# A change to a kernel

A Trainium2 kernel in raw Bass. Each change is traced through the code before it is run; then its result is given, and at the end why.

## The inputs

From the reference program:

~~~python
D_MODEL = 1024
BATCH = 1
SEQ = 512
DEPTH = 1
EPS = 1e-6
A_HEAD_DIM = 64
A_HEADS_PER_GROUP = 4
A_GROUPS = ((128, 1), (512, 4), (2048, 16))
A_HEADS = A_HEADS_PER_GROUP * len(A_GROUPS)
A_WIDTH = A_HEADS * A_HEAD_DIM
A_OUT = A_HEADS_PER_GROUP * A_HEAD_DIM
A_ROT_DIM = A_HEAD_DIM // 4
A_ROPE_THETA = 500000.0
B_HEADS = 8
B_NOPE = 64
B_ROPE = 32
B_QK = B_NOPE + B_ROPE
B_V = 64
B_Q_RANK = 512
B_KV_RANK = 256
B_ROPE_THETA = 10000.0
B_BLOCK = 128
B_OUT = B_HEADS * B_V
D_FF = 4 * D_MODEL
IN_A = 3 * A_WIDTH
IN_B = B_Q_RANK + B_KV_RANK + B_ROPE
IN_G = 2 * D_MODEL
IN_TOTAL = IN_A + IN_B + IN_G
CHUNK = 64
Q_BLOCK = 128
NEG_BIG = -1e30
EXP_CLIP = 60.0
D_MIX = D_MODEL
N_MIXERS = 4
GROUP_W = D_MIX // N_MIXERS
S5_CH = 16
S5_GROUPS = GROUP_W // S5_CH
S5_STATE = 64
S5_DT_MIN = 1e-3
S5_DT_MAX = 1e-1
HG_HEADS = 4
HG_DH = GROUP_W // HG_HEADS
FOX_HEADS = 4
FOX_DH = GROUP_W // FOX_HEADS
ML_HEADS = 4
ML_DH = GROUP_W // ML_HEADS
ML_CONV = 4
F32 = jnp.float32
def setup_inputs(seed=0):
    out = dict(first_inputs(seed))
    for name, value in second_inputs(seed + 1).items():
        if name != "x":
            out[name + "_2"] = value
    return out
def setup_inputs(seed=0):
    import zlib
    import numpy as np
    out = dict(_drawn_inputs(seed))
    spreads = {}
    factors = {'b_gate': 7.981,
     's5_lambda_re_2': 64.0,
     's5_c_re_2': 2.726,
     'mix_gain_2': 5.301,
     'ln_mix_pre_2': 3.481,
     'ln_mix_post_2': 4.694,
     'ln_ffn_pre_2': 4.369,
     'ln_ffn_post_2': 22.994,
     's5_b_re_2': 2.791,
     's5_b_im_2': 2.947,
     's5_c_im_2': 5.696}
    for name, (base, spread) in spreads.items():
        noise = np.random.default_rng([zlib.crc32(name.encode()), seed]).standard_normal(out[name].shape)
        drawn = base * np.exp(spread * noise) if base else spread * noise
        out[name] = jnp.asarray(drawn.astype(out[name].dtype))
    for name, factor in factors.items():
        out[name] = (out[name] * factor).astype(out[name].dtype)
    return out
~~~

## The kernel

This version passes the check below. Parts that the changes do not touch are left out, as marked.

~~~python
from contextlib import ExitStack
import numpy as np
import concourse.bass as bass
from concourse import mybir
ALU = mybir.AluOpType
ACT = mybir.ActivationFunctionType
AX = mybir.AxisListType
F32 = mybir.dt.float32
BF16 = mybir.dt.bfloat16
F32R = mybir.dt.float32r
P = 128
S = 512
T = S // P
# ... lines 14 to 17 left out
DH = 64
# ... lines 19 to 43 left out
        self.sem = sem
        self.base = 0
class Kernel:
    pass
class Split:
    def __init__(self, hi, lo):
        self.hi, self.lo = hi, lo
    def __getitem__(self, at):
        return Split(self.hi[at], self.lo[at])
def plain(x):
    return x.bitcast(F32)
def allocate(nc, ctx, d):
# ... lines 56 to 79 left out
    k.pb = [ctx.enter_context(nc.psum_tensor(f"bank{i}", [P, 512], F32)) for i in range(8)]
# ... lines 81 to 97 left out
class Piece:
    def __init__(self, src, at=0, per=1, row=0):
        self.src, self.at, self.per, self.row = src, at, per, row
# ... lines 101 to 107 left out
    before = k.chunks[g - SLOTS].landed if g >= SLOTS else 0
    k.chunks.append(Weights(pieces, before))
def columns_of(d, name, chunks, per, width, a, b, beside=None):
    out = []
    for i, c in enumerate(chunks):
        src = d[name][c].rearrange("p (k w) -> p k w", k=per)[:, :, a:b]
        out.append(Piece(src, i * per * (b - a), per) if beside is None else Piece(src, beside * (b - a), per, 2 * (b - a)))
# ... lines 115 to 118 left out
def issue_chunks(k, eng, upto):
    upto = min(upto, len(k.chunks))
    for g in range(k.issued, upto):
# ... lines 122 to 124 left out
        for p in k.chunks[g].pieces:
            if p.row:
                dst = k.raw[:, g % SLOTS, 0:p.per * p.row].rearrange("p (k w) -> p k w", k=p.per)
                dst = dst[:, :, p.at:p.at + p.src.shape[2]]
            elif p.per > 1:
                n = p.per * p.src.shape[2]
                dst = k.raw[:, g % SLOTS, p.at:p.at + n].rearrange("p (k w) -> p k w", k=p.per)
# ... lines 132 to 135 left out
def split_hi(k, act, upto):
    upto = min(upto, len(k.chunks))
    for g in range(k.hi_next, upto):
# ... lines 139 to 143 left out
        k.nc.scalar.copy(k.ring.hi[:, g % SLOTS, 0:n], k.raw[:, g % SLOTS, 0:n]).then_inc(k.w_hi.sem, 1)
    k.hi_next = max(k.hi_next, upto)
def split_lo(k, dve, upto):
    upto = min(upto, len(k.chunks))
    for g in range(k.lo_next, upto):
        n = k.chunks[g].n
        dve.wait_ge(k.w_hi.sem, g + 1)
        k.nc.vector.tensor_tensor(k.ring.lo[:, g % SLOTS, 0:n], k.raw[:, g % SLOTS, 0:n],
                                  plain(k.ring.hi[:, g % SLOTS, 0:n]), ALU.subtract).then_inc(k.w_split.sem, 1)
# ... lines 153 to 157 left out
def products(k, out, pairs, first, last):
    n = 0
    for a, b in pairs:
        for x, y in ((a.hi, b.hi), (a.hi, b.lo), (a.lo, b.hi)):
            mm = k.nc.tensor.matmul(out, x, y, start=first and n == 0, stop=last and n == 3 * len(pairs) - 1)
            n += 1
    return mm
# ... lines 165 to 182 left out
class Opening:
    def __init__(self, k, at):
        self.k = k
        self.gain = k.sb("op_gain", at[0], [P, D])
        self.xn = k.sb("op_xn", at[1], [P, 2, D])
        self.junk = k.sb("op_junk", at[2], [P, D])
# ... lines 189 to 208 left out
    def turn(self, pe, t):
        k = self.k
        if t >= 2:
            pe.wait_ge(self.low.sem, self.low.base + 2 * (t - 2) + 2)
        pe.wait_ge(self.scaled.sem, self.scaled.base + t + 1)
        for f in range(KD):
            mm = k.nc.tensor.transpose(self.banks(t)[f // 4][:, f % 4 * P:f % 4 * P + P],
                                       self.xn[:, t % 2, f * P:(f + 1) * P], k.ident[:, :])
            if f % 4 == 3:
                mm.then_inc(self.turned.sem, 1)
    def pe(self, pe, t):
        k = self.k
        if t == 0:
            pe.wait_ge(self.cols_in.sem, 16)
            pe.wait_ge(self.ident_in.sem, 16)
            for f in range(KD):
                mm = k.nc.tensor.transpose(k.pb[f // 4][:, f % 4 * P:f % 4 * P + P],
                                           col(k, "mix_pre", f).to_broadcast([P, P]), k.ident[:, :])
                if f % 4 == 3:
                    mm.then_inc(self.spread.sem, 1)
            self.turn(pe, 0)
        if t + 1 < T:
            self.turn(pe, t + 1)
        if t == 0:
            pe.wait_ge(self.gained.sem, 2)
        pe.wait_ge(self.low.sem, self.low.base + 2 * t + 2)
    def act(self, act):
# ... lines 236 to 238 left out
        def square(t):
# ... lines 240 to 242 left out
            nc.scalar.activation(self.junk[:, :], k.h[:, t, :], ACT.Square, scale=1.0 / 32,
                                 accum_out=self.ms[:, t:t + 1]).then_inc(self.sumsq.sem, 1)
        def high_part(t):
            for c in range(2):
                act.wait_ge(self.turned.sem, self.turned.base + 2 * t + c + 1)
                nc.scalar.copy(k.xT.hi[:, 4 * c:4 * c + 4, t * P:(t + 1) * P],
# ... lines 249 to 267 left out
    def dve(self, dve):
# ... lines 269 to 272 left out
        def scale(t):
# ... lines 274 to 278 left out
        def low_part(t):
            for c in range(2):
                dve.wait_ge(self.high.sem, self.high.base + 2 * t + c + 1)
                v.tensor_tensor(k.xT.lo[:, 4 * c:4 * c + 4, t * P:(t + 1) * P],
                                self.banks(t)[c][:, :].rearrange("p (f e) -> p f e", f=4),
                                plain(k.xT.hi[:, 4 * c:4 * c + 4, t * P:(t + 1) * P]),
# ... lines 285 to 288 left out
        scale(0)
        mean(1)
        scale(1)
        mean(2)
        low_part(0)
        scale(2)
# ... lines 295 to 297 left out
        scale(3)
# ... lines 299 to 306 left out
def stage_norm_T(k, tag, src, width, gain, dst, xn_kb, arrive=None, sync=None):
# ... lines 308 to 313 left out
    with nc.Block() as block:
# ... lines 315 to 319 left out
        def _(act):
# ... lines 321 to 325 left out
            for f in range(kt):
                act.wait_ge(turned.sem, turned.base + f + 1)
                nc.scalar.mul(dst.hi[:, f, :], k.pb[f % 4][:, :], col(k, gain, f)).then_inc(ev_act.sem, 1)
# ... lines 329 to 333 left out
        def _(dve):
# ... lines 335 to 341 left out
            for f in range(kt):
                dve.wait_ge(ev_act.sem, ev_act.base + f + 1)
                nc.vector.scalar_tensor_tensor(out=dst.lo[:, f, :], in0=k.pb[f % 4][:, :], scalar=col(k, gain, f),
                                               in1=plain(dst.hi[:, f, :]), op0=ALU.mult,
# ... lines 346 to 373 left out
def stage_gemm(k, steps, evac, owner=None, act_each=None, dve_each=None, dve_tail=None, pool=None,
# ... lines 375 to 393 left out
    with nc.Block() as block:
# ... lines 395 to 403 left out
        def _(pe):
            seen = set()
            for i, (g, j, out, pairs, first, last) in enumerate(steps):
# ... lines 407 to 417 left out
                mm = products(k, out, pairs, first, last)
                if last:
                    mm.then_inc(done.sem, 1)
                elif i in marks:
                    mm.then_inc(k.w_used.sem, 1)
# ... lines 423 to 474 left out
    free_act.base, free_dve.base = a, v
# ... lines 476 to 481 left out
class Beside:
# ... lines 483 to 494 left out
    def pe(self, pe, r):
        for u in self.span(r, len(self.units)):
            i, half = self.units[u]
            g, j, out, pairs, _, _ = self.steps[i]
            wait_chunk(self.k, pe, g)
            if half == 0 and j >= 2:
                pe.wait_ge(self.free.sem, self.free.base + j - 1)
            n = len(pairs) // 2
            mm = products(self.k, out, pairs[half * n:half * n + n], half == 0, half == 1)
            if half:
                mm.then_inc(self.done.sem, 1)
# ... lines 506 to 513 left out
            act.wait_ge(self.done.sem, self.done.base + j + 1)
            self.evac(act, j, out).then_inc(self.free.sem, 1)
            if i % 2:
                split_hi(self.k, act, min(self.steps[i][0] + 1 + LEAD, self.end + LEAD))
    def dve(self, dve, r):
        if r == 0:
            split_lo(self.k, dve, self.first + LEAD)
            return
        for i in self.tiles(r - 1):
            if i % 2:
                split_lo(self.k, dve, min(self.steps[i][0] + 1 + LEAD, self.end + LEAD))
# ... lines 525 to 531 stand in the diff
        k.sig(n) for n in ("att_scored", "att_negmax", "att_exp", "att_turned", "att_ptT_act", "att_ptT_dve",
                           "att_mixed", "att_out"))
    k.att_n += 1
    probs = k.sb(f"probs{k.att_n}", bufs_kb, [P, 2, 512])
    probsT = k.sb(f"probsT{k.att_n}", bufs_kb + 4, [P, 2, 512])
    ns = max(len(b["segs"]) for b in batches)
    mx = k.sb(f"mx{k.att_n}", bufs_kb + 8, [P, nb, ns])
    nm = k.sb(f"nm{k.att_n}", bufs_kb + 8.5, [P, nb, ns])
    ls = k.sb(f"ls{k.att_n}", bufs_kb + 9, [P, nb, ns])
    li = k.sb(f"li{k.att_n}", bufs_kb + 9.5, [P, nb, ns])
    chain = k.sig("dve_chain")
# ... lines 543 to 548 stand in the diff
            if beside is not None:
                beside.sync(sp)
        @block.tensor
        def _(pe):
            def scores(i):
                b = batches[i]
                if i >= 2:
                    pe.wait_ge(expd.sem, expd.base + i - 1)
                for (c0, c1), parts in zip(b["segs"], b["scores"]):
                    for m, (a, r, lo, hi, *row) in enumerate(parts):
                        at = dict(tile_position=(row[0], 0)) if row else {}
# ... lines 560 to 565 stand in the diff
                if i >= 2:
                    ev = (ev_act, ev_dve)[i % 2]
                    pe.wait_ge(ev.sem, ev.base + i // 2)
                for c in range(0, width(b), P):
                    mm = nc.tensor.transpose(k.pb[2 + i % 2][:, c:c + P], probs[:, i % 2, c:c + P], k.ident[:, :])
                mm.then_inc(turned.sem, 1)
            def mix(i):
                b = batches[i]
                ev = (ev_act, ev_dve)[i % 2]
                pe.wait_ge(ev.sem, ev.base + i // 2 + 1)
                if i >= 2:
                    pe.wait_ge(out_free.sem, out_free.base + i - 1)
                for n, ((c0, c1), vs) in enumerate(zip(b["segs"], b["values"])):
                    for m, v in enumerate(vs):
                        mm = nc.tensor.matmul(k.pb[4 + i % 2][:, n * DH:(n + 1) * DH],
# ... lines 581 to 587 stand in the diff
                        beside.pe(pe, i)
                if 1 <= i <= nb:
                    turn(i - 1)
                if i >= 2:
                    mix(i - 2)
        def evac(who, eng, i):
            w = width(batches[i])
            eng.wait_ge(turned.sem, turned.base + i + 1)
            if i >= 2:
                eng.wait_ge(mixed.sem, mixed.base + i - 1)
            copy_out(k, who, probsT[:, i % 2, 0:w], k.pb[2 + i % 2][:, 0:w]).then_inc(
                (ev_act if who == "act" else ev_dve).sem, 1)
        @block.scalar
        def _(act):
            for i in range(nb + 1):
                if i < nb:
                    b = batches[i]
                    act.wait_ge(negmax.sem, negmax.base + i + 1)
# ... lines 606 to 612 stand in the diff
                if i >= 1 and (i - 1) % 2 == 0:
                    evac("act", act, i - 1)
                if beside is not None:
                    beside.act(act, i)
            if lse is not None:
                act.wait_ge(expd.sem, expd.base + nb)
                nc.scalar.activation(mx[:, :, :], ls[:, :, :], ACT.Ln).then_inc(chain_act.sem, 1)
        @block.vector
        def _(dve):
# ... lines 622 to 643 stand in the diff
                    link(nc.vector.reciprocal(li[:, j, 0:m], ls[:, j, 0:m]))
                    dve.wait_ge(mixed.sem, mixed.base + j + 1)
                    if m == 1:
                        nc.vector.tensor_scalar(b["out"], k.pb[4 + j % 2][:, 0:DH], li[:, j, 0:1], None,
                                                ALU.mult).then_inc(out_free.sem, 1)
                    else:
                        nc.vector.tensor_tensor(
                            b["out"], k.pb[4 + j % 2][:, 0:m * DH].rearrange("p (m e) -> p m e", m=m),
                            li[:, j, 0:m].unsqueeze(2).to_broadcast([P, m, DH]), ALU.mult).then_inc(out_free.sem, 1)
            if lse is not None:
                dve.wait_ge(chain_act.sem, chain_act.base + 1)
                for dst, i, n in lse:
                    nc.vector.tensor_tensor(dst, mx[:, i, 0:n], nm[:, i, 0:n], ALU.subtract)
                chain_act.base += 1
    for s in (scored, negmax, expd, turned, mixed, out_free):
        s.base += nb
    ev_act.base += (nb + 1) // 2
    ev_dve.base += nb // 2
    if beside is not None:
        beside.close()
def turned_as(bank, m, form=0):
    if form < 0:
        return bank[0:m, 0:-form * T].rearrange("p (t e) -> p t e", t=T)
    return bank[0:m, :].rearrange("p (a c) -> p c a", c=form) if form else bank[0:m, :]
def stage_turn(k, items, before=None, sync=None):
# ... lines 669 to 678 left out
    with nc.Block() as block:
# ... lines 680 to 684 left out
        def _(dve):
            if before is not None:
                before(dve).then_inc(fed.sem, 1)
            for j, (_, m, dst, gain, *form) in enumerate(items):
                src = turned_as(k.pb[j % 4], m, *form)
                if isinstance(dst, Split):
                    dve.wait_ge(ev_act.sem, a0 + j + 1)
                    nc.vector.scalar_tensor_tensor(out=dst.lo, in0=src, scalar=1.0 if gain is None else gain,
                                                   in1=plain(dst.hi), op0=ALU.mult,
# ... lines 694 to 698 left out
        def _(act):
            for j, (_, m, dst, gain, *form) in enumerate(items):
                src = turned_as(k.pb[j % 4], m, *form)
                if isinstance(dst, Split):
                    act.wait_ge(turned.sem, turned.base + j + 1)
                    nc.scalar.mul(dst.hi, src, 1.0 if gain is None else gain).then_inc(ev_act.sem, 1)
# ... lines 705 to 720 left out
    ev_act.base, ev_dve.base = a, v
# ... lines 722 to 730 left out
class Closing:
    def __init__(self, k, tag, g, lhs, phases, gain_name, at, pre=None, part=None, needs=None, out=None, aside=None):
# ... lines 733 to 736 left out
        self.gain = k.sb(f"cl_gain_{tag}", at[0], [P, D])
        self.z = k.sb(f"cl_z_{tag}", at[1], [P, D])
        self.junk = k.sb(f"cl_junk_{tag}", at[2], [P, D])
        if pre is not None:
            self.gain2 = k.sb(f"cl_gain2_{tag}", at[3], [P, D])
            self.xn = k.sb(f"cl_xn_{tag}", at[4], [P, 2, D])
# ... lines 743 to 747 left out
    def bank(self, t, c):
        return self.k.pb[4 * c + t]
# ... lines 750 to 761 left out
    def sync(self, sp, after=None):
# ... lines 763 to 782 left out
    def pe(self, pe, held=None):
        k, nc = self.k, self.k.nc
        def product(p, t, c, start, stop):
            g = self.first + 2 * p + c
            return products(k, self.bank(t, c)[:, :], [(self.lhs(f, t), slot(k, g, i * 512, i * 512 + 512))
                                                       for i, f in enumerate(self.phases[p])], start, stop)
        def turn(t):
            for f in range(KD):
                if f % 4 == 0:
                    pe.wait_ge(self.xs.sem, self.xs.base + 2 * t + f // 4 + 1)
                mm = nc.tensor.transpose(self.bank(t, f // 4)[:, f % 4 * P:f % 4 * P + P],
                                         self.xn[:, t % 2, f * P:(f + 1) * P], k.ident[:, :])
                if f % 4 == 3:
                    mm.then_inc(self.turned.sem, 1)
        last = len(self.phases) - 1
        for p in range(last):
            for c in range(2):
                wait_chunk(k, pe, self.first + 2 * p + c)
                if (p, c) in self.needs:
                    pe.wait_ge(*self.needs[p, c])
                for t in range(T):
                    if p == 0 and held:
                        pe.wait_ge(*held[4 * c + t])
                    mm = product(p, t, c, p == 0, False)
                mm.then_inc(k.w_used.sem, 1)
        for c in range(2):
            wait_chunk(k, pe, self.first + 2 * last + c)
        if (last, 0) in self.needs:
            pe.wait_ge(*self.needs[last, 0])
        for t in range(T):
            for c in range(2):
                product(last, t, c, last == 0, True).then_inc(self.done.sem, 1)
                if self.pre is not None and t >= 2 and c == 0:
                    turn(t - 2)
        if self.pre is not None:
            turn(2)
            if self.aside is not None:
                pe.wait_ge(self.low.sem, self.low.base + 2)
                self.aside.turn(pe, self.bank(0, 0))
            turn(3)
    def square_y(self, act, t, c):
        nc, x = self.k.nc, 2 * t + c
        if self.part is None:
# ... lines 826 to 829 left out
            src = self.bank(t, c)[:, :]
# ... lines 831 to 836 left out
        nc.scalar.activation(self.junk[:, self.cols(c)], src, ACT.Square, scale=1.0 / 32,
                             accum_out=self.ms[:, x:x + 1]).then_inc(self.sq_y.sem, 1)
    def square_h(self, act, t):
        for c in range(2):
# ... lines 841 to 843 left out
            self.k.nc.scalar.activation(self.junk[:, self.cols(c)], self.k.h[:, t, self.cols(c)], ACT.Square, scale=1.0 / 32,
                                        accum_out=self.ms[:, x:x + 1]).then_inc(self.sq_h.sem, 1)
    def high_part(self, act, t):
        for c in range(2):
            act.wait_ge(self.turned.sem, self.turned.base + 2 * t + c + 1)
            self.k.nc.scalar.copy(self.k.xT.hi[:, 4 * c:4 * c + 4, t * P:(t + 1) * P],
                                  self.bank(t, c)[:, :].rearrange("p (f e) -> p f e", f=4)).then_inc(self.high.sem, 1)
# ... lines 851 to 855 left out
    def act(self, act):
# ... lines 857 to 873 left out
        if norm:
            self.high_part(act, 3)
            if self.aside is not None:
                self.aside.keep(act, self.bank(0, 0))
# ... lines 878 to 893 left out
    def dve(self, dve):
# ... lines 895 to 897 left out
        def take(t, c):
            x = 2 * t + c
            if self.part is None:
# ... lines 901 to 906 left out
                v.tensor_tensor(self.z[:, self.cols(c)], self.bank(t, c)[:, :], self.gain[:, self.cols(c)],
                                ALU.mult).then_inc(self.scaled.sem, 1)
            else:
                dve.wait_ge(self.done.sem, self.done.base + x + 1)
                y = self.part[:, t, self.cols(c)]
                v.tensor_tensor(y, y, self.bank(t, c)[:, :], ALU.add).then_inc(self.taken.sem, 1)
# ... lines 913 to 915 left out
        def scale(t, c):
# ... lines 917 to 936 left out
        def low_part(t):
            for c in range(2):
                dve.wait_ge(self.high.sem, self.high.base + 2 * t + c + 1)
                hi = plain(k.xT.hi[:, 4 * c:4 * c + 4, t * P:(t + 1) * P])
                v.tensor_tensor(k.xT.lo[:, 4 * c:4 * c + 4, t * P:(t + 1) * P],
                                self.bank(t, c)[:, :].rearrange("p (f e) -> p f e", f=4), hi,
                                ALU.subtract).then_inc(self.low.sem, 1)
        if self.aside is not None:
            self.aside.scale(dve)
# ... lines 946 to 950 left out
        for t in range(T):
            if self.part is not None:
                take(t, 1)
                scale(t, 0)
# ... lines 955 to 958 left out
            else:
                scale(t, 1)
# ... lines 961 to 1004 left out
def gemm(k, g, kt, per, tiles, j, banks=range(8)):
    steps = []
    for k0 in range(0, kt, per):
        k1 = min(k0 + per, kt)
        for n, (m, cols, lhs, rhs, (c0, width, row)) in enumerate(tiles):
            pairs = []
            for f in range(k0, k1):
                w = slot(k, g, (f - k0) * row + c0, (f - k0) * row + c0 + width)
# ... lines 1013 to 1016 left out
def token_tiles(lhs, cols, row):
    return [(P, n, lambda f, t=t, perm=perm: lhs(perm, f, t), None, (c0, n, row)) for c0, n, perm in cols for t in range(T)]
def feature_tiles(rhs, cols, row, m=P):
    return [(m, S, None, lambda f: rhs[:, f, :], (c0, m, row)) for c0 in cols]
FULL_DEPTH = ((0, 1, 2, 3), (4, 5, 6, 7))
FFN2_DEPTH = ((0, 1, 2, 3), (8, 9), (4, 5, 6, 7))
def first_block(k):
# ... lines 1024 to 1055 left out
    qkT = lambda grp, f, lo: qk[lo:lo + DH, grp, :, f * P:(f + 1) * P]
# ... lines 1057 to 1067 left out
    batches, lse = [], []
    for grp in range(3):
        for h in range(A_HEADS):
            lo = DH * (h % 2)
            q, kk = qkT(grp, h // 2, lo), qkT(grp, 2 + h // 2, lo)
            if grp:
                mask = (k.mask_d4, k.mask_d16)[grp - 1]
                batches.append(dict(
                    segs=[(t * P, (t + 1) * P) for t in range(T)],
                    scores=[[(q[:, t, :], kk[:, t, :], t * P, (t + 1) * P),
# ... lines 1078 to 1080 left out
                lse.append((oA[:, grp, :, 256 + h], len(batches) - 1, T))
            else:
                for t in range(T):
# ... lines 1084 to 1086 left out
                    batches.append(dict(
                        segs=[(0, w)],
                        scores=[[(q[:, t, :], kk[:, a:b, :], 0, w),
# ... lines 1090 to 1092 left out
                    lse.append((oA[:, grp, t, 256 + h:257 + h], len(batches) - 1, 1))
# ... lines 1094 to 1099 left out
    stage_attention(k, batches, DH ** -0.5, 185, lse, Beside(k, steps, evac_gates, len(batches)))
# ... lines 1101 to 1150 left out
    batches = []
    for t in range(T):
        for h in range(B_HEADS):
            batches.append(dict(
                segs=[(0, S)], scores=[[(qTb[0:96, h, t * P:(t + 1) * P], kTb[0:96, h, :], 0, S)]],
                values=[[vB[:, u, h, :] for u in range(T)]], out=oB[:, t, h * DH:(h + 1) * DH]))
    stage_attention(k, batches, B_QK ** -0.5, 185)
# ... lines 1158 to 1169 left out
    def low(dve, f):
        dve.wait_ge(high.sem, high.base + f + 1)
        return nc.vector.tensor_tensor(mixT.lo[:, f, :], ga[:, f, :], plain(mixT.hi[:, f, :]), ALU.subtract)
# ... lines 1173 to 1184 left out
    def split_sum(act, j):
        if j < 2 * KD:
            nc.scalar.activation(gates[:, j, :], gates[:, j, :], ACT.Sigmoid).then_inc(gate_made.sem, 1)
        for f in (j - KD - 2,) if j < 2 * KD else (KD - 2, KD - 1):
            if f >= 0:
                act.wait_ge(summed.sem, summed.base + f + 1)
                nc.scalar.copy(mixT.hi[:, f, :], ga[:, f, :]).then_inc(high.sem, 1)
# ... lines 1192 to 1228 left out
    def evac_ff(who, eng, j, ps):
# ... lines 1230 to 1233 left out
        if who == "act":
# ... lines 1235 to 1238 left out
            return nc.scalar.activation(hid.hi[:, f, :], r[:, n % 2, :], ACT.Square)
        nc.vector.tensor_tensor(r2[:, n % 2, :], r[:, n % 2, :], r[:, n % 2, :], ALU.mult).then_inc(rr.sem, 1)
        eng.wait_ge(rr.sem, rr.base + n + 1)
        return nc.vector.tensor_tensor(hid.lo[:, f, :], r2[:, n % 2, :], plain(hid.hi[:, f, :]), ALU.subtract)
# ... lines 1243 to 1259 left out
def stage_combine(k, oA):
# ... lines 1261 to 1268 left out
    with nc.Block() as block:
# ... lines 1270 to 1294 left out
        def _(act):
            act.wait_ge(done.sem, 3)
            nc.scalar.activation(w3[:, :, :, :], w3[:, :, :, :], ACT.Exp).then_inc(done.sem, 1)
    return oc
def second_block(k, out):
    nc, g = k.nc, k.g
    fm = k.sb("fm", 104, [P, 14, S])
    grow = k.sb("grow", 132, [P, 3, S])
    tm = k.sb("tm", 138, [P, 5, T, 256])
    k.fm, k.grow, k.tm = fm, grow, tm
# ... lines 1305 to 1356 left out
    def high_part(act, j):
        if j < len(tile) and tile[j][0] == "up":
            act.wait_ge(taken.sem, b_taken + j + 1)
            nc.scalar.copy(hid.hi[:, tile[j][2], :], full[:, tile[j][1] % 2, :]).then_inc(high.sem, 1)
    def low_part(dve, j):
        if j and tile[j - 1][0] == "up":
# ... lines 1363 to 1365 left out
            nc.vector.tensor_tensor(hid.lo[:, f, :], full[:, n % 2, :], plain(hid.hi[:, f, :]),
# ... lines 1367 to 1370 left out
def s5_poles(k):
# ... lines 1372 to 1376 left out
    def by_act(act):
        a.activation(DT, col(k, "log_dt", 0, 8), ACT.Exp).then_inc(hand.sem, 1)
        act.wait_ge(hand.sem, 2)
        a.activation(MAG, MAG, ACT.Exp).then_inc(hand.sem, 1)
# ... lines 1381 to 1420 left out
class S5Inputs:
# ... lines 1422 to 1435 left out
    def scale(self, dve):
# ... lines 1437 to 1449 left out
    def turn(self, pe, bank):
        k = self.k
        pe.wait_ge(self.scaled.sem, self.scaled.base)
        for c in range(2):
            for jj in range(2):
                x = k.nc.tensor.transpose(bank[:, (2 * c + jj) * P:(2 * c + jj + 1) * P],
                                          self.bb[:, c, 4 * jj:4 * jj + 4, :].rearrange("p j c -> p (j c)"),
                                          k.ident[:, :])
        x.then_inc(self.turned.sem, 1)
    def keep(self, act, bank):
        act.wait_ge(self.turned.sem, self.turned.base + 1)
        self.k.nc.scalar.copy(self.bT[:, :, :, :].rearrange("p c j e -> p (c j e)"), bank[:, :])
# ... lines 1462 to 1493 left out
def stage_proj2(k, g):
    nc = k.nc
    fm, grow, tm = k.fm, k.grow, k.tm
# ... lines 1497 to 1501 left out
    uT = fm[:, 0:2, :]
# ... lines 1503 to 1523 left out
    def copy(act, j):
        ps = outs[j]
        if j < j_tm:
# ... lines 1527 to 1532 left out
            if FOX_Q <= f < FOX_Q + 2:
                return nc.scalar.mul(fm[:, f, :], ps, DH ** -0.5)
            return nc.scalar.copy(fm[:, f, :], ps)
# ... lines 1536 to 1538 left out
        at = 2 if i == 0 else 0
        return nc.scalar.copy(tm[:, at:at + 2, t, :], ps.rearrange("p (m e) -> p m e", m=2))
    with nc.Block() as block:
# ... lines 1542 to 1545 left out
        def _(pe):
            def inject(n):
# ... lines 1548 to 1552 left out
                for c in range(2):
                    mm = nc.tensor.matmul(k.pb[4 + c][:, :], bT[q:q + 32, c, n // 4, :], uT[q:q + 32, n // 4, :],
                                          start=True, stop=True, tile_position=(q, 0))
                mm.then_inc(bu.sem, 1)
            def project(n):
                q = 32 * (n % 4)
                pe.wait_ge(prod.sem, prod.base + n + 1)
                nc.tensor.matmul(k.pb[6 + n // 4][q:q + 32, :], cT[:, 0, n, :], bufs[n % 2][:, 0, :], start=True,
                                 stop=False, tile_position=(0, q), skip_group_check=True)
                nc.tensor.matmul(k.pb[6 + n // 4][q:q + 32, :], cT[:, 2, n, :], ei[:, n, :], start=False,
                                 stop=True, tile_position=(0, q), skip_group_check=True).then_inc(out_done.sem, 1)
            seen = set()
            for i, (c, j, out, pairs, start, last) in enumerate(steps):
# ... lines 1566 to 1575 left out
                mm = products(k, out, pairs, start, last)
                if last:
                    mm.then_inc(done.sem, 1)
                elif i in marks:
                    mm.then_inc(k.w_used.sem, 1)
# ... lines 1581 to 1638 left out
def stage_s5_gelu(k, yS, g):
# ... lines 1640 to 1649 left out
    with nc.Block() as block:
# ... lines 1651 to 1655 left out
        def _(dve):
# ... lines 1657 to 1664 left out
            v.tensor_tensor(gs.lo[:, :, :], gT[:, :, :], plain(gs.hi[:, :, :]), ALU.subtract).then_inc(hand.sem, 1)
# ... lines 1666 to 1671 left out
        def _(act):
            act.wait_ge(hand.sem, hand.base + 1)
            nc.scalar.activation(t1[:, :, :], t1[:, :, :], ACT.Sigmoid,
                                 scale=2.0 * float(np.sqrt(2.0 / np.pi))).then_inc(hand.sem, 1)
            act.wait_ge(hand.sem, hand.base + 3)
            nc.scalar.copy(gs.hi[:, :, :], gT[:, :, :]).then_inc(hand.sem, 1)
# ... lines 1678 to 1682 left out
        def _(pe):
# ... lines 1684 to 1688 left out
            for t in range(T):
                for f in range(2):
                    c = (t % 2) * 256 + f * P
                    mm = nc.tensor.transpose(k.pb[4 + t // 2][:, c:c + P], gT[:, f, t * P:(t + 1) * P], k.ident[:, :])
                mm.then_inc(turned.sem, 1)
# ... lines 1694 to 1697 left out
def stage_gate_rows(k):
# ... lines 1699 to 1712 left out
    with nc.Block() as block:
        @block.sync
        def _(sp):
            sp.wait_ge(split.sem, split.base + 2)
            sp.wait_ge(ones.sem, ones.base + 3)
            for dst, row, i in ((k.f_left, 0, 0), (k.f_right, 2, 1), (k.m_row, 0, 2)):
                for p in range(2):
                    sp.dma_start(plain(dst[row + p::32, :]), plain(parts[i][0:4, p, :])).then_inc(moved.sem, 16)
        @block.scalar
        def _(act):
            act.wait_ge(hand.sem, hand.base + 1)
            nc.scalar.activation(e[0:4, :, :], e[0:4, :, :], ACT.Exp).then_inc(hand.sem, 1)
# ... lines 1725 to 1727 left out
            nc.scalar.activation(k.mcol[:, :, :].rearrange("p t h -> p (t h)"), k.pb[1][:, 0:16], ACT.Exp)
        @block.vector
        def _(dve):
# ... lines 1731 to 1740 left out
            R = [rows[0:4, i, :] for i in range(5)]
# ... lines 1742 to 1750 left out
            for i, row in enumerate((0, 1, 3)):
                x = v.tensor_copy(parts[i][0:4, 0, :], R[row])
            x.then_inc(split.sem, 1)
            dve.wait_ge(split.sem, split.base + 1)
            for i, row in enumerate((0, 1, 3)):
                x = v.tensor_tensor(parts[i][0:4, 1, :], R[row], plain(parts[i][0:4, 0, :]), ALU.subtract)
# ... lines 1757 to 1764 left out
        def _(pe):
            pe.wait_ge(hand.sem, hand.base + 4)
            for t in range(T):
                nc.tensor.transpose(k.pb[0][:, 4 * t:4 * t + 4], rows[0:4, 2, t * P:(t + 1) * P], k.ident[0:4, 0:4])
                mm = nc.tensor.transpose(k.pb[1][:, 4 * t:4 * t + 4], rows[0:4, 4, t * P:(t + 1) * P],
                                         k.ident[0:4, 0:4])
            mm.then_inc(hand.sem, 1)
# ... lines 1772 to 1775 left out
class Convolution:
    def __init__(self, k):
        self.k = k
        k.conv = k.sb("conv", 32, [P, 4, S])
        self.cs = k.sb("convs", 40, [P, 4, S])
        self.summed, self.sigmoid = k.sig("conv_summed"), k.sig("conv_sigmoid")
    def sync(self, sp):
        pass
    def pe(self, pe, r):
        pass
    def act(self, act, r):
        if r == 5:
            for f in range(4):
                act.wait_ge(self.summed.sem, self.summed.base + f + 1)
                self.k.nc.scalar.activation(self.cs[:, f, :], self.k.conv[:, f, :],
                                            ACT.Sigmoid).then_inc(self.sigmoid.sem, 1)
    def dve(self, dve, r):
        k, v, cv = self.k, self.k.nc.vector, self.k.conv
        if r < 4:
            link = Chain(dve, k.sig("dve_chain"))
            x = k.fm[:, 10 + r, :]
            link(v.tensor_scalar(cv[:, r, :], x, col(k, "conv_w", 4 * r + 3), None, ALU.mult))
            for i in (1, 2):
                link(v.scalar_tensor_tensor(out=cv[:, r, i:], in0=x[:, 0:S - i],
                                            scalar=col(k, "conv_w", 4 * r + 3 - i), in1=cv[:, r, i:],
                                            op0=ALU.mult, op1=ALU.add))
            v.scalar_tensor_tensor(out=cv[:, r, 3:], in0=x[:, 0:S - 3], scalar=col(k, "conv_w", 4 * r),
                                   in1=cv[:, r, 3:], op0=ALU.mult, op1=ALU.add).then_inc(self.summed.sem, 1)
        elif 8 <= r < 12:
            f = r - 8
            dve.wait_ge(self.sigmoid.sem, self.sigmoid.base + f + 1)
            v.scalar_tensor_tensor(out=cv[:, f, :], in0=self.cs[:, f, :], scalar=1.0 if f < 2 else DH ** -0.5,
                                   in1=cv[:, f, :], op0=ALU.mult, op1=ALU.mult)
    def close(self):
        self.summed.base += 4
# ... lines 1811 to 1820 stand in the diff
                scores=[[(q[:, t * P:w], kk[:, 0:w], 0, w),
                         (k.f_left[32 * h:32 * h + 4, t * P:w], k.f_right[32 * h:32 * h + 4, 0:w], 0, w, 32 * h),
# ... lines 1823 to 1829 stand in the diff
    v1 = k.sb("v_one", 158, [P, T, 4, DH + 1])
    chain = k.sig("dve_chain")
    v1_made = k.sig("v_one_made")
    decay = k.sb("ml_decay", 163, [P, 2, S])
    pT = k.sb("ml_pT", 190.5, [P, 2, T, S])
    nb = 16
    dm, qk, ex, pp, mixed, outd = (k.sig(x) for x in ("ml_logs", "ml_scores", "ml_decay", "ml_probs", "ml_mixed", "ml_out"))
    dn = k.sb("ml_den", 167.125, [P, 3, T])
    with nc.Block() as block:
        @block.tensor
        def _(pe):
            def scores(b):
                h, u = divmod(b, T)
                lo = DH * (h % 2)
                c0 = u * P
                if b >= 2:
                    pe.wait_ge(ex.sem, ex.base + b - 1)
                nc.tensor.matmul(k.pb[b % 2][:, c0:S], k.f_right[32 * h:32 * h + 2, 0:P],
                                 k.m_row[32 * h:32 * h + 2, c0:S], start=True, stop=False,
                                 tile_position=(32 * h, 0), skip_group_check=True)
                nc.tensor.matmul(k.pb[b % 2][:, c0:c0 + P], k.identb[:, :], k.mask_col[:, :], start=False,
                                 stop=True, skip_group_check=True).then_inc(dm.sem, 1)
                if b >= 2:
                    pe.wait_ge(pp.sem, pp.base + b - 1)
                nc.tensor.matmul(k.pb[2 + b % 2][:, c0:S], cv[lo:lo + DH, 2 + h // 2, c0:c0 + P],
                                 cv[lo:lo + DH, h // 2, c0:S], start=True, stop=True).then_inc(qk.sem, 1)
            def mix(h):
                pe.wait_ge(pp.sem, pp.base + 4 * h + 4)
                if h == 0:
                    pe.wait_ge(v1_made.sem, v1_made.base + 2)
                if h >= 2:
                    pe.wait_ge(outd.sem, outd.base + h - 1)
                for t in range(T):
                    for u in range(t + 1):
                        mm = nc.tensor.matmul(k.pb[4 + h % 2][:, t * 65:t * 65 + 65], pT[:, h % 2, u, t * P:(t + 1) * P],
                                              v1[:, u, h, :], start=u == 0, stop=u == t, skip_group_check=True)
                mm.then_inc(mixed.sem, 1)
            for h in range(5):
                if h < 4:
                    for u in range(T):
                        scores(4 * h + u)
                if h >= 1:
                    mix(h - 1)
        @block.scalar
        def _(act):
            for b in range(nb):
# ... lines 1876 to 1880 left out
                nc.scalar.activation(decay[:, b % 2, u * P:S], k.pb[b % 2][:, u * P:S], ACT.Exp,
                                     bias=k.acol[:, u, h:h + 1]).then_inc(ex.sem, 1)
        @block.vector
        def _(dve):
# ... lines 1885 to 1899 left out
            for b in range(nb):
# ... lines 1901 to 1911 left out
    for s in (dm, qk, ex, pp):
        s.base += nb
# ... lines 1914 to 1917 left out
class HgrnGates:
    def __init__(self, k):
# ... lines 1920 to 1922 left out
        self.kk = k.sb("hg_k", 168, [P, 2, S])
        self.rst = k.sb("hg_reset", 178.5, [P, 2, S])
        self.X = k.sb("hg_x", 182.5, [P, 2, 2, S])
        self.lbt = k.sb("hg_lbt", 206.5, [P, 4, 2])
        self.hand = k.sig("hg_hand")
    def act(self, act, r):
        k, X, lbt, hand, a = self.k, self.X, self.lbt, self.hand, self.k.nc.scalar
        z = k.fm[:, 4:6, :]
        if r == 3:
            link = Chain(act, k.sig("act_chain"))
            act.wait_ge(hand.sem, hand.base + 1)
            a.activation(lbt[:, 0, :], lbt[:, 0, :], ACT.Exp)
            link(a.activation(X[:, 0], X[:, 0], ACT.Exp))
            a.activation(X[:, 0], X[:, 0], ACT.Ln, bias=1.0)
            a.activation(X[:, 1], X[:, 1], ACT.Exp).then_inc(hand.sem, 1)
        elif r == 7:
            act.wait_ge(hand.sem, hand.base + 3)
            a.activation(X[:, 1], X[:, 1], ACT.Ln, bias=1.0)
            a.activation(self.kk[:, :, :], z, ACT.Sigmoid, scale=-1.0).then_inc(hand.sem, 1)
    def dve(self, dve, r):
        k, X, lf, lbt, rst, hand, v = self.k, self.X, self.lf, self.lbt, self.rst, self.hand, self.k.nc.vector
        link = Chain(dve, k.sig("dve_chain"))
        z = k.fm[:, 4:6, :]
        if r == 1:
            lb = col(k, "hg_lb", 0, 2)
            v.tensor_tensor(lbt[:, 0, :], lb, lb, ALU.subtract)
            v.tensor_scalar(X[:, 1], z, -1.0, 60.0, ALU.mult, ALU.min)
            v.tensor_scalar(lf[:, :, :], z, 0.0, None, ALU.min)
            link(v.tensor_scalar(X[:, 0], z, -1.0, None, ALU.mult))
            v.tensor_tensor(X[:, 0], X[:, 0], z, ALU.min).then_inc(hand.sem, 1)
        elif r == 5:
# ... lines 1954 to 1959 left out
            link(v.tensor_tensor(lf[:, :, :], lf[:, :, :], X[:, 0], ALU.subtract))
            v.tensor_tensor(X[:, 1], X[:, 1], lbt[:, 2, :].unsqueeze(2).to_broadcast([P, 2, S]),
                            ALU.mult).then_inc(hand.sem, 1)
        elif r == 10:
# ... lines 1964 to 1966 left out
            link(v.tensor_tensor(lf[:, :, :], lf[:, :, :], X[:, 1], ALU.add))
            v.tensor_tensor(self.kk[:, :, :], self.kk[:, :, :],
# ... lines 1969 to 1974 left out
def stage_hgrn(k, hg):
    nc = k.nc
    q = k.fm[:, 2:4, :]
    lf, b, kk, rst, X = hg.lf, hg.b, hg.kk, hg.rst, hg.X
# ... lines 1979 to 1988 left out
    with nc.Block() as block:
        @block.gpsimd
        def _(pool):
            g = nc.gpsimd
            for i in range(1, 8):
                n = halves[i]
                x, bb = cut(X[:, i % 2], n), cut(b[:, :, :], n)
# ... lines 1996 to 2004 left out
        def _(dve):
            v = nc.vector
            link = Chain(dve, chain)
            def exponents(i):
                n = halves[i]
                x = cut(X[:, i % 2], n)
# ... lines 2011 to 2020 left out
            def operands(i):
# ... lines 2022 to 2025 left out
                x, zz = cut(X[:, i % 2], n), cut(Z[:, i % 2], n)
                v.tensor_tensor(zz[:, :, 1, :], x[:, :, 1, :], cut(q, n)[:, :, 1, :], ALU.mult)
                v.tensor_tensor(zz[:, :, 0, :], x[:, :, 0, :], cut(kk[:, :, :], n)[:, :, 0, :],
# ... lines 2029 to 2051 left out
        def _(act):
            for i in range(1, nl):
# ... lines 2054 to 2057 left out
                nc.scalar.activation(X[:, i % 2], X[:, i % 2], ACT.Exp).then_inc(ex.sem, 1)
        @block.tensor
        def _(pe):
            for i in range(nl):
                if i >= 1:
                    pe.wait_ge(zr.sem, zr.base + i)
                for h in range(4):
# ... lines 2065 to 2067 left out
                    lo, f = DH * (h % 2), h // 2
                    L = kk[lo:lo + DH, f, :] if i == 0 else Z[lo:lo + DH, i % 2, f, :]
                    R = q[lo:lo + DH, f, :] if i == 0 else Z[lo:lo + DH, i % 2, f, :]
# ... lines 2071 to 2078 left out
                    for s0, t0, w, c in blocks:
                        mm = nc.tensor.matmul(ps[:, c:c + w], L[:, s0:s0 + P], R[:, t0:t0 + w], start=True, stop=True,
                                              skip_group_check=True)
                    mm.then_inc(sc.sem, 1)
# ... lines 2083 to 2085 left out
    at = {(0, 1): 0, (2, 3): 1, (0, 2): 2, (0, 3): 3, (1, 2): 4, (1, 3): 5}
    with nc.Block() as block:
        @block.tensor
        def _(pe):
            for h in range(4):
                for t in range(T):
                    for u in range(t + 1):
                        a = acc[:, h, t * P:(t + 1) * P] if u == t else off[:, h, at[(u, t)], :]
                        mm = nc.tensor.matmul(k.pb[4 + h][:, t * DH:(t + 1) * DH], a, k.tm[:, 0, u, h * DH:(h + 1) * DH],
                                              start=u == 0, stop=u == t, skip_group_check=True)
                mm.then_inc(mixed.sem, 1)
# ... lines 2097 to 2104 left out
        def _(dve):
            first.means(dve, ((0, 256), (512, 1024)), 1)
            first.scale(dve, ((0, 256), (512, 1024)), 1)
# ... lines 2108 to 2112 left out
    with nc.Block() as block:
# ... lines 2114 to 2120 left out
        def _(dve):
            first.means(dve, ((256, 512),), 2)
            first.scale(dve, ((256, 512),), 2)
class HeadNorms:
# ... lines 2125 to 2152 left out
    def means(self, dve, cols, n):
# ... lines 2154 to 2157 left out
        for i, c in enumerate(cols):
            dve.wait_ge(self.squared.sem, self.squared.base - len(cols) + i + 1)
            h = slice(c[0] // DH, c[1] // DH)
            link(v.tensor_reduce(ss[:, :, h], self.heads(self.sq, c), AX.X, ALU.add))
            if c[0] == 0:
                link(v.tensor_reduce(self.s4[:, :], ss[:, :, 0:4], AX.X, ALU.add))
# ... lines 2164 to 2166 left out
    def scale(self, dve, cols, n):
# ... lines 2168 to 2180 left out
        c0 = 768 if n == 1 else 256
        v.tensor_tensor(k.ycat[:, :, c0:c0 + 256], k.ycat[:, :, c0:c0 + 256], sg[:, 2 - n], ALU.mult)
def order_weights(k):
# ... lines 2184 to 2198 left out
    for q in range(MLP1_PARTS):
        whole("w_ff1", range(4 * q, 4 * q + 4))
        first = 8 * (q // 2) + 2 * (q % 2)
        at = (0, 1, 4, 5) if q < MLP1_PARTS - 1 else (0, 4, 1, 5)
        whole("w_ff2", [first + i for i in at])
    for name, pair, a, b in PROJ2_FEATURES:
        add_weights(k, *columns_of(d, name, pair, 4, 512 if name == "w_fm" else 352, a, b))
# ... lines 2206 to 2221 left out
def chunked(w, width, per):
    kk, n = w.shape
    return np.ascontiguousarray(w.reshape(kk // P // per, per, P, n // width, width)
# ... lines 2225 to 2227 left out
def constants():
    bf = mybir.dt.np(BF16)
    c = {"ident": np.eye(P, dtype=np.float32), "identb": np.eye(P).astype(bf)}
    q, kk = np.arange(P)[:, None], np.arange(3 * P)[None, :] - P
    c["mask_band"] = np.where(np.abs(q - kk) <= 64, 0.0, NEG).astype(bf)
# ... lines 2233 to 2254 left out
def layout(x):
# ... lines 2256 to 2290 left out
    at = dict(s5u=0, hgq=256, hgf=512, hgi=768, hgg=1024, foxq=1280, foxk=1536, foxv=1792, mlq=2052, mlk=2308,
              mlv=2564, mlo=2820)
    part = lambda *names: [w[:, at[n]:at[n] + 256] for n in names]
# ... lines 2294 to 2339 left out
~~~

## The check

Each version is built for the chip and then run in the instruction-level simulator with its race detector on. The run must end, and the outputs must be finite and agree with the reference within bounds. A version can fail by a data race, a semaphore race, a deadlock, NaN or inf, wrong values, a read of memory that it has not written, or a refusal by the build. The simulator fills memory that was never written with NaN and refuses most reads of bytes that still belong to an earlier tile.

## Change 1, to the kernel above

~~~diff
--- before.py
+++ after.py
@@ -525,7 +525,7 @@
     def close(self):
         self.done.base += len(self.steps)
         self.free.base += len(self.steps)
-def stage_attention(k, batches, scale, bufs_kb, lse=None, beside=None):
+def stage_attention(k, batches, scale, bufs_kb, lse=None, beside=None, paired=False):
     nc = k.nc
     nb = len(batches)
     scored, negmax, expd, turned, ev_act, ev_dve, mixed, out_free = (
@@ -543,6 +543,8 @@
     chain_act = k.sig("act_chain")
     def width(b):
         return b["segs"][-1][1]
+    def bank(i):
+        return k.pb[(0, 1, 6, 7)[i % 4]] if paired else k.pb[i % 2]
     with nc.Block() as block:
         @block.sync
         def _(sp):
@@ -560,6 +562,18 @@
                         mm = nc.tensor.matmul(k.pb[i % 2][:, lo:hi], a, r, start=m == 0,
                                               stop=m == len(parts) - 1, skip_group_check=True, **at)
                 mm.then_inc(scored.sem, 1)
+            def scores_of_pair(i):
+                if i >= 4:
+                    pe.wait_ge(expd.sem, expd.base + i - 2)
+                n = len(batches[i]["scores"][0])
+                for m in range(n):
+                    for ii in (i, i + 1):
+                        a, r, lo, hi, *row = batches[ii]["scores"][0][m]
+                        at = dict(tile_position=(row[0], 0)) if row else {}
+                        mm = nc.tensor.matmul(bank(ii)[:, lo:hi], a, r, start=m == 0, stop=m == n - 1,
+                                              skip_group_check=True, **at)
+                        if m == n - 1:
+                            mm.then_inc(scored.sem, 1)
             def turn(i):
                 b = batches[i]
                 pe.wait_ge(expd.sem, expd.base + i + 1)
@@ -581,7 +595,18 @@
                                               probsT[:, i % 2, c0 + m * P:c0 + (m + 1) * P], v,
                                               start=m == 0, stop=m == len(vs) - 1, skip_group_check=True)
                 mm.then_inc(mixed.sem, 1)
-            for i in range(nb + 2):
+            for i in range(0, nb + 4, 2) if paired else ():
+                if i < nb:
+                    scores_of_pair(i)
+                    beside.pe(pe, i)
+                    beside.pe(pe, i + 1)
+                if 2 <= i <= nb:
+                    turn(i - 2)
+                    turn(i - 1)
+                if i >= 4:
+                    mix(i - 4)
+                    mix(i - 3)
+            for i in range(nb + 2) if not paired else ():
                 if i < nb:
                     scores(i)
                     if beside is not None:
@@ -606,7 +631,7 @@
                     if i >= 2:
                         act.wait_ge(turned.sem, turned.base + i - 1)
                     for n, (c0, c1) in enumerate(b["segs"]):
-                        e = nc.scalar.activation(probs[:, i % 2, c0:c1], k.pb[i % 2][:, c0:c1], ACT.Exp,
+                        e = nc.scalar.activation(probs[:, i % 2, c0:c1], bank(i)[:, c0:c1], ACT.Exp,
                                                  bias=nm[:, i, n:n + 1], scale=scale,
                                                  accum_out=ls[:, i, n:n + 1])
                     e.then_inc(expd.sem, 1)
@@ -622,22 +647,23 @@
             link = Chain(dve, chain)
             if lse is not None:
                 link(nc.vector.memset(ls[:, :, :], 1.0))
-            for i in range(nb + 2):
+            lag = 4 if paired else 2
+            for i in range(nb + lag):
                 if i < nb:
                     b = batches[i]
                     m = len(b["segs"])
                     dve.wait_ge(scored.sem, scored.base + i + 1)
                     w = width(b)
                     link(nc.vector.tensor_reduce(
-                        mx[:, i, 0:m], k.pb[i % 2][:, 0:w].rearrange("p (m w) -> p m w", m=m), AX.X, ALU.max))
+                        mx[:, i, 0:m], bank(i)[:, 0:w].rearrange("p (m w) -> p m w", m=m), AX.X, ALU.max))
                     nc.vector.tensor_scalar(nm[:, i, 0:m], mx[:, i, 0:m], -scale, None,
                                             ALU.mult).then_inc(negmax.sem, 1)
                 if 1 <= i <= nb and (i - 1) % 2 == 1:
                     evac("dve", dve, i - 1)
                 if beside is not None and i <= nb:
                     beside.dve(dve, i)
-                if i >= 2:
-                    j = i - 2
+                if i >= lag:
+                    j = i - lag
                     b = batches[j]
                     m = len(b["segs"])
                     dve.wait_ge(expd.sem, expd.base + j + 1)
@@ -1811,10 +1837,10 @@
         self.sigmoid.base += 4
 def stage_fox(k):
     batches = []
-    for h in range(4):
-        lo = DH * (h % 2)
-        q, kk = k.fm[lo:lo + DH, 6 + h // 2, :], k.fm[lo:lo + DH, 8 + h // 2, :]
-        for t in range(T):
+    for pair in range(2):
+        for t, h in ((t, 2 * pair + i) for t in range(T) for i in range(2)):
+            lo = DH * (h % 2)
+            q, kk = k.fm[lo:lo + DH, 6 + h // 2, :], k.fm[lo:lo + DH, 8 + h // 2, :]
             w = (t + 1) * P
             batches.append(dict(
                 segs=[(0, w)],
@@ -1823,7 +1849,7 @@
                          (k.identb[:, :], k.mask_row[:, :], t * P, w)]],
                 values=[[k.tm[:, 2, u, h * DH:(h + 1) * DH] for u in range(t + 1)]],
                 out=k.ycat[:, t, 512 + h * DH:512 + (h + 1) * DH]))
-    stage_attention(k, batches, 1.0, 158, beside=Convolution(k))
+    stage_attention(k, batches, 1.0, 158, beside=Convolution(k), paired=True)
 def stage_mlstm(k, hg):
     nc = k.nc
     cv = k.conv
~~~

### Trace

1. Hunks in order.
   - `stage_attention` gains `paired=False`.
   - `bank(i)` gives `k.pb[(0, 1, 6, 7)[i % 4]]` when paired, else `k.pb[i % 2]`.
   - `scores_of_pair(i)` interleaves the matmuls of batches i and i+1. It waits on `expd` and increments `scored`.
   - The PE loop gets a form in steps of 2: scores at i, turns at i-2 and i-1, mixes at i-4 and i-3.
   - ACT's exp and DVE's max read `bank(i)`.
   - DVE writes its outputs `lag` trips late, 4 when paired.
   - `stage_fox` orders batches by head pair, then t, then head, and passes `paired=True`.

2. Other callers. With `paired` false, `bank(i)` is `k.pb[i % 2]`, the bank that `scores` still writes. `lag` is 2 and the old PE loop runs. The first block's calls are therefore unchanged, and its `Beside` never meets banks 6 and 7 in the scores role.

3. Fox batches. nb = 2*4*2 = 16. Indices 0 to 7 are (t,h) = (0,0),(0,1),(1,0),(1,1),(2,0),(2,1),(3,0),(3,1), and 8 to 15 repeat that with heads 2 and 3. Each even i shares t with i+1, so both have the same width and three parts: q by kk, `f_left` by `f_right`, and identb by mask. `n = len(batches[i]["scores"][0])` is 3 for both. The slices are built inside the loop with current h and t. Each output `k.ycat[:, t, 512 + h * DH:512 + (h + 1) * DH]` is written once, and all 16 appear.

4. PSUM coverage. Scores use banks 0, 1, 6 and 7, `turn` uses 2 and 3, and `mix` uses 4 and 5, so nothing overlaps inside the stage. `Convolution.pe` is `pass`, so nothing beside writes 6 or 7. Could they still hold S5 results? `project` in `stage_proj2` writes `k.pb[6 + n // 4]`. The lines that evacuate it and the order of the stages are left out. `stage_s5_gelu` takes `yS` as an argument, and its printed transposes use banks 4 and 5. No printed line reads 6 or 7 after this stage expecting old data, so no fault is shown there.

5. Do two open groups clear each other's bits? For i=0, the order is bank 0 start, bank 1 start, bank 0 middle, bank 1 middle, bank 0 last, bank 1 last. The Trainium skill's PSUM page says a first matmul clears bits only in its own 2 KiB bank on the written quadrants. The two groups lie in different banks, so neither clears the other's. Part 0 covers 0:w with start, so max and exp over 0:w read only fresh columns. w is at most 512, one bank.

6. Row tiles. Head 1 has q in rows 64 to 127 and `f_left` at row 32, both into one bank (1 or 7). Head 2 has q in rows 0 to 63 and `f_left` at row 64. The skill's PSUM page warns that writes from different row tiles into one bank can collide. This adjacency existed when each batch issued its parts back to back. Now a matmul to the other bank stands between two parts of one bank. The newly adjacent pairs, such as head 0's q in bank 0 and head 1's q in bank 1, target separate banks. The change adds no new same-bank pair.

7. Reuse of score banks. Pair i reuses the banks of i-4 and i-3. `pe.wait_ge(expd.sem, expd.base + i - 2)` at i=4 demands 2, that is exps 0 and 1. At i=6 it demands 4, exps 2 and 3. At i=14 it demands 12, exps 10 and 11. DVE's max of the same bank precedes its exp: the max goes through `link`, the dependent `nm` op increments `negmax`, and exp waits for `negmax.base + i + 1`. One wait on `expd` therefore covers both readers.

8. `scored` increments. They come at m=2, first for i and then for i+1, 16 in all against `s.base += nb`. DVE waits for i+1. The TensorE page says matmuls complete in program order, so count i+1 means bank(i) is complete while bank(i+1) may still be written. That is another bank.

9. PE order by hand: S0 S1 | S2 S3 T0 T1 | S4 S5 T2 T3 M0 M1 | S6 S7 T4 T5 M2 M3. T2 needs `expd` 3 and `ev_act` 1. Exp 2 needs `turned` 1, and evac 0 needs `turned` 1. T3 needs `expd` 4 and `ev_dve` 1; exp 3 needs `turned` 2, and DVE evacuates 1 at trip 2. Both are available from T0 and T1.

10. Could T4 hang, being ahead of M2? It needs `ev_act` 2, evac 2, which waits for `mixed` 1. M0 is one trip earlier. T5 needs `ev_dve` 2, evac 3, which waits for `mixed` 2, and M1 is earlier too. ACT trip 5 does exp 5 (`turned` 4) before evac 4 (`turned` 5, `mixed` 3). T5 needs exp 5, M2 follows T5, then evac 4 goes. No cycle.

11. Later DVE outputs. M2 needs `out_free` 1, written at DVE trip 4. That trip needs `scored` 5, then evac 3 (`turned` 4, `mixed` 2), all satisfied at PE's i=4. M3 needs `out_free` 2 at DVE trip 5, which needs `scored` 6 and `mixed` 2. DVE trip 6 needs `scored` 7, then evac 5: `turned` 6 and `mixed` 4. M3 gives the latter and depends only on trip 5. The pattern repeats: at i=8, T6 needs exp 6 and evac 4, both released by M2. M4 needs output 2 from DVE trip 6, and M5 needs output 3 from trip 7.

12. The end. PE i=16 runs T14 T15 M12 M13, and i=18 runs M14 M15. M13 needs `out_free` 12, DVE trip 15. DVE trip 16 does evac 15 on `mixed` 14, given by M13, then output 12. M14 needs `out_free` 13. M15 needs 14, from trip 17 on `mixed` 14. Trips 18 and 19 finish 14 and 15. `out_free` totals 16 and `ev_act` and `ev_dve` 8 each, matching the bases.

13. The two-slot buffers. Exp i rewrites `probs[:, i % 2]` after `turned` i-1, so T(i-2) is done. Evac i rewrites probsT after `mixed` i-1, so M(i-2) is done. T(i) rewrites its bank after the matching evac. Does lag 4 leave mix banks exposed? M(i) waits `out_free.base + i - 1`, output i-2, the previous user of bank 4+i%2. `ls`, `li`, `nm` and `mx` are indexed by batch, so the delay reuses none.

14. Convolution. DVE trips 0 to 3 raise `summed` to 4, ACT trip 5 makes the sigmoids, and DVE trips 8 to 11 use them. Both engines still call it at the same r, up to 16. ACT reaches it after evac 4, which needs M2 and so DVE trip 4. DVE waits only at trips 8 to 11, so no cycle forms. `beside.pe` exists and does nothing.

15. Weighing. No certain or possible fault appears in the printed lines. The riskiest new access is the interleaved writing of banks 6 and 7. Inside the stage it is closed by `pe.wait_ge(expd.sem, expd.base + i - 2)` and separate zero regions. The residual doubt is an unseen holder of banks 6 and 7 and the inherited row-tile adjacency. The forecast is that the version should pass.

Verdict before the run: it passes the check (chance of passing: 90 in 100).

### Result

The version passed the check. It also gave the right result on a Trainium2 chip.

## Why change 1 passed

A near version deadlocked:

~~~text
DeadlockException: Deadlock detected!
simulate(): machine quiescent with 13 timeline(s) still parked — deadlock:
  Core 0: DVE waits for PE, PE waits for ACT, ACT waits for DVE.
  Core 0: DVE is stuck at I-9357 (TensorScalarPtr, kernel.py:672): att_mixed (Sem139) is 56 and must be >= 57. PE I-9075 (Matmult, kernel.py:594) would add 1, but comes 3 instructions after I-9071, where PE is stuck; 15 more instructions would add to it.
  Core 0: PE is stuck at I-9071 (EventSemaphore, just before kernel.py:584): att_exp (Sem135) is 59 and must be >= 60. ACT I-9250 (Activation, kernel.py:634) would add 1, but comes 1 instruction after I-9249, where ACT is stuck; 12 more instr
~~~

From that version to this one:

~~~diff
--- before.py
+++ after.py
@@ -648,5 +648,6 @@
             if lse is not None:
                 link(nc.vector.memset(ls[:, :, :], 1.0))
-            for i in range(nb + 2):
+            lag = 4 if paired else 2
+            for i in range(nb + lag):
                 if i < nb:
                     b = batches[i]
@@ -662,6 +663,6 @@
                 if beside is not None and i <= nb:
                     beside.dve(dve, i)
-                if i >= 2:
-                    j = i - 2
+                if i >= lag:
+                    j = i - lag
                     b = batches[j]
                     m = len(b["segs"])
~~~

The tightest place is the distance between DVE and the paired PE loop. PE now issues T2 and T3 ahead of M0. T3 waits for `expd` 4, exp 3 waits for `negmax` 4, and DVE writes that in trip 3. So DVE must reach trip 3 without needing M0.

`lag = 4 if paired else 2` keeps this right: output 0, with its wait on `mixed`, comes in trip 4, after the maxima of batches 0 to 4.

The near version took `j = i - 2`, so DVE stopped in trip 2. The message fits a base of 56, which is likely 24 plus 32 batches of the earlier attentions. `att_mixed` is 56 and needs 57, which is M0. `att_exp` is 59 and needs 60, which is T3's wait for exp 3. By the code, the stuck ACT wait is likely `negmax.base + i + 1` for batch 3.

The rule comes from the code and the message: each engine issues its waits in order, so a wait placed before the signal that its producer needs closes a cycle.

The trace in hindsight. The forecast was right. Steps 9 to 11 decided it. Step 11 places output 0 in DVE trip 4 and follows `out_free`, `mixed` and both evacuations; step 12 carries that to trip 19. Step 9 leaves the exp 3, `negmax` 4, DVE trip 3 link unwritten, and that link is what the near version broke. Step 4 rested on left-out lines for an earlier holder of banks 6 and 7; the simulator pass settles that for the check. Step 6 left the row-tile adjacency open; the right result on the chip shows no harm there in that run.

To carry over. When a PE loop is changed to issue two batches per trip, recount how many maxima DVE must deliver before the first product it waits for, and check that its delayed output comes after them.
